# A change to a kernel

A Trainium2 kernel in Tile. Each change is traced through the code before it is run; then its result is given, and at the end why.

## The inputs

From the reference program:

~~~python
D_MODEL = 1024
BATCH = 1
SEQ = 256
DEPTH = 2
BRANCH_WIDTH = 512
N_BRANCHES = 3
SWA_Q_HEADS = 8
SWA_KV_HEADS = 2
SWA_GROUP = SWA_Q_HEADS // SWA_KV_HEADS
SWA_HEAD_DIM = BRANCH_WIDTH // SWA_Q_HEADS
WINDOW = 128
N_BUCKETS = 32
MAX_DISTANCE = 128
CONV_CHANNELS = BRANCH_WIDTH
CONV_WIDTH = 31
MLA_HEADS = 8
MLA_Q_RANK = 256
MLA_KV_RANK = 128
MLA_NOPE_DIM = 64
MLA_ROPE_DIM = 32
MLA_V_DIM = BRANCH_WIDTH // MLA_HEADS
ROPE_THETA = 10000.0
Q_BLOCK = 128
D_FF = 4 * D_MODEL
EPS = 1e-6
NEG_INF = -1e30
IN_SPLIT_SIZES = (
    SWA_Q_HEADS * SWA_HEAD_DIM,
    SWA_KV_HEADS * SWA_HEAD_DIM,
    SWA_KV_HEADS * SWA_HEAD_DIM,
    2 * CONV_CHANNELS,
    MLA_Q_RANK,
    MLA_KV_RANK,
    MLA_ROPE_DIM,
    N_BRANCHES * D_MODEL,
)
IN_COLS = sum(IN_SPLIT_SIZES)
IN_SPLIT_POINTS = tuple(sum(IN_SPLIT_SIZES[: i + 1]) for i in range(len(IN_SPLIT_SIZES) - 1))
DEPTH_2 = 1
GRID_W = 64
CTX_LEN = 256
H_RET = 4
RET_DK = 128
RET_DV = 128
RET_W = H_RET * RET_DV
def setup_inputs(seed=0):
    out = dict(first_inputs(seed))
    for name, value in second_inputs(seed + 1).items():
        if name != "x":
            out[name + "_2"] = value
    return out
def setup_inputs(seed=0):
    import zlib
    import numpy as np
    out = dict(_drawn_inputs(seed))
    spreads = {}
    factors = {'swa_sinks': 5.902,
     'g_q_norm': 4.025,
     'g_kv_norm': 3.303,
     'b_conv_ln': 3.579,
     'norm_mix_post_2': 4.203,
     'norm_ffn_post_2': 6.246,
     'gdn_a_log_2': 2.812,
     'ret_gn_w_2': 4.008,
     'gdn_norm_w_2': 4.677}
    for name, (base, spread) in spreads.items():
        noise = np.random.default_rng([zlib.crc32(name.encode()), seed]).standard_normal(out[name].shape)
        drawn = base * np.exp(spread * noise) if base else spread * noise
        out[name] = jnp.asarray(drawn.astype(out[name].dtype))
    for name, factor in factors.items():
        out[name] = (out[name] * factor).astype(out[name].dtype)
    return out
~~~

## The kernel

This version passes the check below. Parts that the changes do not touch are left out, as marked.

~~~python
import math
from collections import deque
from contextlib import ExitStack
import numpy as np
import concourse.bass as bass
import concourse.tile as tile
from concourse import mybir
F32 = mybir.dt.float32
F32R = mybir.dt.float32r
BF16 = mybir.dt.bfloat16
I32 = mybir.dt.int32
AF = mybir.ActivationFunctionType
# ... lines 13 to 15 left out
P = 128
D = 1024
S = 256
KD = D // P
# ... lines 20 to 24 left out
def _t5_thresholds():
    t = list(range(16))
# ... lines 27 to 29 left out
    for j in range(16, 32):
        t.append(int(n[np.argmax(large >= j)]))
    return t
NE = 64
# ... lines 34 to 39 left out
SHD = 2
TIERS = ((0, 128), (12, 64), (40, 32))
ORDER = (0, 2, 0, 0, 1, 1, 0, 1, 1, 0, 1, 2, 0, 1, 1, 2)
CST = {"cst3": ["iota", "r63", "glt", "lt3", "c63"], "cst": ["ident", "cols"], "cstm": ["mca", "mca2", "mband", "dup"],
       "cst2": ["le", "ge", "lt", "gt", "id32"] + [f"{a}{1 << i}" for i in range(5) for a in "lu"]
       + ["ropec", "ropes", "ip1", "rip", "dfw", "dbw", "cols2"]}
def _consts():
    c = {}
    i = np.arange(P)
    c["ident"] = np.eye(P)
# ... lines 50 to 60 left out
        same = r // (2 * s) == j // (2 * s)
# ... lines 62 to 83 left out
    cols = np.zeros((P, 8))
    cols[:, 0] = np.array([t5[j] for j in range(32)] * 4)
    cols[:, 1] = i
    cols[:, 2] = i % 64
    r = i % 64
    f = np.exp(np.float32(-math.log(10000.0)) * np.arange(16, dtype=np.float32) / np.float32(16)).astype(np.float32)
    cols[:, 3] = f[r % 16]
    cols[:, 4] = np.where(r < 32, 0.25, 0.0)
    cols[:, 5] = np.where(r < 32, PI / 2, 0.0)
    cols[:, 6] = np.where(r < 32, 1.0, np.where(r < 48, -1.0, 1.0))
    cols[:, 7] = i % 32
    c["cols"] = cols
    dup = np.zeros((P, P))
    for kk in range(64):
        dup[kk, 64 + kk % 32] = 1.0
        dup[kk, 96 + kk % 32] = 1.0
# ... lines 100 to 102 left out
        at = 0
# ... lines 104 to 114 left out
def _layout(inp):
# ... lines 116 to 128 left out
    at = 0
    for l in range(DEPTH):
        for n in VEC_L:
# ... lines 132 to 134 left out
            vec.append(m)
# ... lines 136 to 138 left out
        vec.append(m)
# ... lines 140 to 142 left out
        vec.append(m)
    voff["g_final"] = at
    vec.append(_cols(a["g_final"]))
# ... lines 146 to 166 left out
    vec, at = [], 0
    for n, m in (("c", _cols(a["c_2"][0])), ("c_ctx", _cols(a["c_ctx_2"])), ("b_mod", _cols(a["b_mod_2"][0])),
# ... lines 169 to 178 left out
        vec.append(m)
# ... lines 180 to 193 left out
    o["w_gu"] = np.ascontiguousarray(gu.transpose(0, 2, 1, 3)).reshape(NE, P, KD * 512)
    dn = a["w_down_2"][0].reshape(NE, 2, P, 2, 512)
    o["w_ed"] = np.ascontiguousarray(dn.transpose(0, 2, 3, 1, 4)).reshape(NE, P, 2048)
    return o, off, voff
class Kern:
    def __init__(self, tc, A, coff, voff, out, dbg=None):
        self.tc, self.nc, self.A, self.coff, self.voff, self.out = tc, tc.nc, A, coff, voff, out
        self.dbg = dbg
        self.mp = self.wlo = None
        self.es = ExitStack()
        self.pre = deque()
        self.scr = tc.nc.dram_tensor("scratch", (NE, P, 2), F32).ap()
    def dump(self, name, ap):
        if self.dbg is not None and name in self.dbg:
            self.nc.sync.dma_start(self.dbg[name], ap)
    @staticmethod
    def drain(*gens):
        for g in gens:
            for _ in g:
                pass
    @staticmethod
    def lockstep(*gens):
        gens = list(gens)
        while gens:
            for g in list(gens):
# ... lines 219 to 226 left out
    def merge(*streams):
        live = [[g, 0, n] for g, n in streams]
        while live:
# ... lines 230 to 234 left out
    def mm(self, out, l, r, start, stop):
        return self.nc.tensor.matmul(out, l, r, start=start, stop=stop)
    def mm3(self, out, L, R, n, start=True, stop=True):
        for k in range(n):
            for i, (l, r) in enumerate(((0, 0), (0, 1), (1, 0))):
                self.mm(out, L[l](k), R[r](k), start and i == 0 and k == 0, stop and i == 2 and k == n - 1)
    def act(self, out, in_, f, **kw):
        self.nc.scalar.activation(out, in_, f, **kw)
    def tt(self, out, a, b, op, eng=None):
        (eng or self.nc.vector).tensor_tensor(out, a, b, op)
    def ts(self, out, a, s1, op0, s2=None, op1=None, eng=None):
        e = eng or self.nc.vector
        if op1 is None:
            return e.tensor_scalar(out, a, s1, None, op0)
        return e.tensor_scalar(out, a, s1, s2, op0, op1)
    def stt(self, out, a, s, b, op0, op1):
        self.nc.vector.scalar_tensor_tensor(out, a, s, b, op0, op1)
    def split(self, hi, lo, src, lo_eng=None):
        self.act(hi, src, AF.Copy)
        self.tt(lo, src, hi.bitcast(F32), ALU.subtract, lo_eng)
# ... lines 255 to 260 left out
    def wload(self, src, n, pre=True):
        if pre and self.pre:
            return self.pre.popleft()
# ... lines 264 to 266 left out
        self.split(hi[:, :n], lo[:, :n], raw[:, :n], self.wlo)
        return hi[:, :n], lo[:, :n]
    def pd(self):
        return self.psd.tile([P, 512], F32, name="pd", tag="pd", bufs=3)
    def pm(self):
        return self.psm.tile([P, 512], F32, name="pm", tag="pm", bufs=4)
# ... lines 273 to 277 left out
    def c(self, name):
        part, o, n = self.coff[name]
        return self.cst[part][:, o:o + n]
    def setup(self, ctx, part, wctx):
# ... lines 282 to 296 left out
        for i in range(0, KD * S, 512):
            nc.sync.dma_start(x[:, i:i + 512], A["xT"][:, i:i + 512])
            if i < 1024 and part != "moe":
                self.pre.append(self.wload(A["w_q0"][i // 512], WCH, False))
        nc.scalar.dma_start(self.cst["cst"], A["cst"])
        self.ident = self.c("ident")
# ... lines 303 to 316 left out
    def rope_tables(self, ap):
        nc, cp, pq = self.nc, self.cp1, self.pq
        cols = self.c("cols")
        fr, ph, pi2, sg = cols[:, 3:4], cols[:, 4:5], cols[:, 5:6], cols[:, 6:7]
# ... lines 321 to 344 left out
    def t5_bias(self, tp):
# ... lines 346 to 348 left out
        first = tp.tile([P, 1], F32, name="first")
        th = self.c("cols")[:, 0:1]
        self.ts(first, th, 0.0, ALU.not_equal)
        dl = tp.tile([P, 8], F32, name="dl")
        self.ts(dl, rb[:, 1], first, ALU.mult)
# ... lines 354 to 366 left out
        for b in range(2):
            nk = 32 if b == 0 else 64
            ng = 4 * nk
            for h0 in range(0, nk, 16):
                n = tp.tile([P, 16, P], I32, name="n", bufs=2)
                self.tt(n, self.pq[:, None, b * P:(b + 1) * P].to_broadcast([P, 16, P]),
                        pk[:, b * 32 + h0:b * 32 + h0 + 16][:, :, None].to_broadcast([P, 16, P]),
                        ALU.subtract, nc.gpsimd)
                oh = tp.tile([P, 16, P], BF16, name="oh", bufs=2)
# ... lines 376 to 385 left out
    def rsqrt(self, src, n, scale, eps, sm=None):
# ... lines 387 to 392 left out
        for _ in range(3):
# ... lines 394 to 397 left out
    def rows(self, cols, dst):
        ps = self.pm()
        for t in range(2):
            self.mm(ps[:, t * P:(t + 1) * P], cols[:, t:t + 1].to_broadcast([P, P]), self.ident, True, True)
        self.act(dst, ps[:, :S], AF.Copy)
        return dst
    def rstd(self, sqs, n, name, dst=None):
        ps = self.pst_()
        for t in range(2):
            for k, sq in enumerate(sqs):
# ... lines 408 to 410 left out
    def rstd_rows(self, sqs, n, tmp):
        ps = self.pm()[:, 0:S]
        for k, sq in enumerate(sqs):
# ... lines 414 to 426 left out
    def dense_g(self, src, kt, nt, X, cb, m=P, kparts=1, per=1, pair=2):
        full = not isinstance(X, (tuple, list))
        ps = None
        for f in range(nt):
            if f % pair == 0:
                ps = self.pd()
# ... lines 433 to 456 left out
    def attend(self, mp, b, h0, score, evac, sink, vtok, vcol, Y):
# ... lines 458 to 466 left out
        st = mp.tile([P, 4, 4], F32, name="st", tag="st", bufs=2)
        nc.vector.tensor_reduce(st[:, 0], sc[:, :, :nk], AX.X, ALU.max)
        if sink is not None:
            sk = sink[:, h0:h0 + 4]
            self.tt(st[:, 0], st[:, 0], sk, ALU.max)
        self.ts(st[:, 1], st[:, 0], -1.0, ALU.mult)
        for h in range(4):
            self.act(sc[:, h, :nk], sc[:, h, :nk], AF.Exp, bias=st[:, 1, h:h + 1], accum_out=st[:, 2, h:h + 1])
        if sink is not None:
            self.tt(st[:, 0], sk, st[:, 0], ALU.subtract)
            self.act(st[:, 0], st[:, 0], AF.Exp)
            self.tt(st[:, 2], st[:, 2], st[:, 0], ALU.add)
        nc.vector.reciprocal(st[:, 3], st[:, 2])
        yield
        for h in range(4):
            self.act(sc[:, h, :nk], sc[:, h, :nk], AF.Copy, scale=st[:, 3, h:h + 1])
        pT = mp.tile([P, 2, 4, P], F32, name="pT", tag="pT", bufs=2)
        for kt in range(b + 1):
            ps = self.pm()
            for h in range(4):
                nc.tensor.transpose(ps[:, h * P:(h + 1) * P], sc[:, h, kt * P:(kt + 1) * P], self.ident)
            self.act(pT[:, kt], ps.rearrange("p (h q) -> p h q", h=4), AF.Copy)
            yield
        ps = self.pm()
# ... lines 491 to 498 left out
        self.split(Y[0][:, j:j + 2, b * P:(b + 1) * P], Y[1][:, j:j + 2, b * P:(b + 1) * P], o)
    def mix(self, l, XG, r):
        tp = lambda n: self.tc.tile_pool(name=f"{n}{l}", bufs=1, reuse_waits="tile")
        with tp("q") as qp:
            Q = self.queries(l, XG, r, qp)
# ... lines 504 to 520 left out
    def ff(self, l, XM, r, fp, res):
        for hf in range(2):
            H = self.hilo("H", 16, fp)
            def cb_up(f, ps, nf):
# ... lines 525 to 527 left out
                self.split(H[0][:, f:f + 2], H[1][:, f:f + 2], t)
            yield from self.dense_g(lambda i: self.A[f"w_up{l}"][hf * 16 + i], KD, 16, XM, cb_up)
            last = l == DEPTH - 1
            if hf:
                res["X"] = None if last else self.hilo("X", KD)
                res["acc"] = [self.acc_() for _ in range(2 if last else 1)]
            def cb_dn(f, ps, nf):
                t = self.ap.tile([P, 2, S], F32, name="bt", tag="bt", bufs=2)
                self.tt(t, self.two(ps), r[:, None, :].to_broadcast([P, 2, S]), ALU.mult)
# ... lines 537 to 548 left out
    def queries(self, l, XG, r, qp):
        nc, A, two = self.nc, self.A, self.two
        rb = r[:, None, :].to_broadcast([P, 2, S])
        qT = qp.tile([P, 4, S], F32, name="qT")
        kk = qp.tile([P, 2, S], F32, name="kk")
        vT = qp.tile([P, S], F32, name="vT")
        def cb_q(f, ps, nf):
# ... lines 556 to 558 left out
            for g in range(2):
                for hf in range(2):
                    self.tt(kk[hf * 64:(hf + 1) * 64, g, :], ps[g * 64:(g + 1) * 64, 0:S], r[g * 64:(g + 1) * 64], ALU.mult)
# ... lines 562 to 564 left out
        ps = self.pm()
        for t in range(2):
            nc.tensor.transpose(ps[:, t * P:(t + 1) * P], vT[:, t * P:(t + 1) * P], self.ident)
        self.act(vtok.rearrange("p a b -> p (a b)"), ps[:, :2 * P], AF.Copy)
        return r, rb, qT, kk, vtok
    def mixer(self, l, XG, Q, mp):
        nc, ap, A = self.nc, self.ap, self.A
        two = self.two
        r, rb, qT, kk, vtok = Q
# ... lines 574 to 590 left out
        def score_a(b, h, o):
            hp = (h % 2) * 64
            self.mm(o, qT[hp:hp + 64, h // 2, b * P:(b + 1) * P], kk[hp:hp + 64, h // 4, 0:P * (b + 1)], True, True)
# ... lines 594 to 606 left out
        def latents():
# ... lines 608 to 611 left out
            rq.append(self.rstd([sq[:, 0], sq[:, 1]], 256, f"rq{l}")[1])
# ... lines 613 to 616 left out
            self.split(C[0], C[1], cq)
# ... lines 618 to 626 left out
        def gates(n, gs, f):
            g = mp.tile([P, 2, S], F32, name="gb", tag="gb", bufs=NGB)
            gs.append(g)
            return gate(n, f, 2, g)
        def branch(n, Y, f, gate):
            def cb(_, ps, nf):
# ... lines 633 to 638 left out
                if n == 2:
                    self.split(M[0][:, f:f + 2], M[1][:, f:f + 2], m[:, f:f + 2])
# ... lines 641 to 645 left out
        def cb_uq(f, ps, nf):
            self.tt(qc[:, f:f + 2], two(ps), rq[0][:, None, :].to_broadcast([P, 2, S]), ALU.mult)
        def score_c(b, h, o):
            self.mm(o, qc[:, h, b * P:(b + 1) * P], kc[:, h, 0:P * (b + 1)], True, True)
        def evac_c(b, h, ps, dst):
            m = self.c("mca2" if b else "mca")
            self.tt(dst, ps, m[:, None, :].to_broadcast([P, 2, P * (b + 1)]), ALU.add)
        def latent():
# ... lines 654 to 658 left out
            self.act(kc[64:128], ps[64:128, None, 0:S].to_broadcast([64, 8, S]), AF.Copy)
            wk = self.wload(A[f"w_uk{l}"][0], 1024)
            for h0 in range(0, 8, 2):
                ps = self.pd()
# ... lines 663 to 668 left out
            vc.append(mp.tile([P, 4, S], F32, name="vc", tag="vc").rearrange("p (a b) t -> p a (b t)", a=2))
            for t in range(2):
                ps = self.pd()
# ... lines 672 to 685 left out
        ps = self.pm()
# ... lines 687 to 699 left out
        for j in range(4):
# ... lines 701 to 704 left out
            self.split(yb[0][:, j], yb[1][:, j], cv[:, j])
# ... lines 706 to 731 left out
    def modulation(self, js, mp):
        nc = self.nc
        for j in js:
            for hf in range(2):
                acc = [mp.tile([P, 512], F32, name=f"acc{a}", tag=f"acc{a}") for a in range(2 if j < 2 else 1)]
                for k in range(KD):
# ... lines 738 to 740 left out
                    for a, x in reversed(list(enumerate(acc))):
# ... lines 742 to 748 left out
                for a, x in enumerate(acc):
# ... lines 750 to 757 left out
        if 0 in js:
# ... lines 759 to 798 left out
    def tr4(self, dst, srcs, scale=None):
        ps = self.pm()
        for i, x in enumerate(srcs):
            self.nc.tensor.transpose(ps[:, i * P:(i + 1) * P], x, self.ident)
# ... lines 803 to 809 left out
    def rope2(self, dst, ps, f, scale, pool):
        C, Sn = (self.c(n)[:, None, :].to_broadcast([P, 2, S]) for n in ("ropec", "ropes"))
# ... lines 812 to 832 left out
        ps = self.pst_()
# ... lines 834 to 841 left out
    def state_features(self, X, base, pool, rope, F):
# ... lines 843 to 869 left out
        F["be"] = base.tile([P, 2, 8], F32, name="be")
        def cb_ab(f, ps, nf):
# ... lines 872 to 874 left out
            for t in range(2):
                self.nc.tensor.transpose(pt[:, t * 16:(t + 1) * 16], ab[:, t * P:(t + 1) * P], self.ident[0:16, 0:16])
# ... lines 877 to 880 left out
    def gdn_gates(self, p3, la, be, pool):
# ... lines 882 to 886 left out
        self.tt(x, p3[:, :, 0:8], self.v("2dtb", None, 0, 8)[:, None, :].to_broadcast([P, 2, 8]), ALU.add)
# ... lines 888 to 901 left out
        self.stt(la, e, -1.0, al[:, None, :].to_broadcast([P, 2, 8]), ALU.mult, ALU.mult)
    def b4(self, x):
        return x[:, :, None].to_broadcast([P, 4, P])
# ... lines 905 to 917 left out
    def gdn_prep(self, F, d, n, pool, kk, qk, G):
        nc = self.nc
        la, be = F["la"][:, n, d * 4:d * 4 + 4], F["be"][:, n, d * 4:d * 4 + 4]
        tri = self.c("ge" if d else "le")
        gp = self.pm()
        for h in range(4):
            self.mm(gp[:, h * P:(h + 1) * P], la[:, h:h + 1].to_broadcast([P, P]), tri, True, True)
# ... lines 925 to 934 left out
        G["egl"], G["tail"], G["neb"], G["be"], G["eg"] = gc[:, 2], gc[:, 3], gc[:, 4], be, gc[:, 5]
# ... lines 936 to 942 left out
        self.tt(T, E, kk, ALU.mult)
# ... lines 944 to 951 left out
        m4 = lambda name, p=slice(0, P): self.c(name)[p, None, :].to_broadcast([p.stop - p.start, 4, 32])
        b32 = [slice(i, i + 32) for i in range(0, P, 32)]
        X, Y, C = (pool.tile([P, 4, 32], F32, name=n, tag=n, bufs=2) for n in ("iX", "iY", "iC"))
# ... lines 955 to 964 left out
        for s in (2, 4, 8, 16):
# ... lines 966 to 971 left out
            yp = self.pm()
            for h in range(4):
                for a in b32:
                    self.mm(yp[a, h * 32:(h + 1) * 32], C[a, h], Y[a, h], True, True)
            self.tt(Y, Y, q4(yp[:, 0:P]), ALU.subtract)
# ... lines 977 to 980 left out
        B = slice(64 * d, 64 * d + 64)
# ... lines 982 to 1000 left out
        A = slice(64 - B.start, 128 - B.start)
# ... lines 1002 to 1013 left out
    def gdn_step(self, F, G, n, s_old, s_new, pool, o):
# ... lines 1015 to 1029 left out
        if s_new is not None:
            sp = self.pm()
            vt = pool.tile([P, 4, P], F32, name="vt", tag="gr", bufs=2)
            self.tt(vt, vn, self.b4(G["tail"]), ALU.mult, self.nc.gpsimd)
# ... lines 1034 to 1055 left out
    def context(self, c2):
        nc, A = self.nc, self.A
        tp = lambda n: self.tc.tile_pool(name=n, bufs=1, reuse_waits="tile")
        with tp("cb") as base:
            with tp("c1") as pool:
                X = self.hilo("Xc", KD, pool)
                cT = [pool.tile([P, 4, S], F32, name="cT", tag="fT", bufs=2) for _ in range(2)]
                for i, x in enumerate(cT):
# ... lines 1064 to 1070 left out
                for _ in range(PAD):
# ... lines 1072 to 1091 left out
    def gdn_preps(self, F, pool, out, G):
        def chunk(n):
            K = F["gkT"][:, :, n * P:(n + 1) * P]
            M = [(None, None)] * 2
            for i, m in enumerate((("gt", "lt"), ("le", "ge"))[:1 + out]):
# ... lines 1097 to 1103 left out
                for d in range(2):
                    self.tt(M[i][d], ks, self.c(m[d])[:, None, :].to_broadcast([P, 4, P]), ALU.mult, self.nc.gpsimd)
# ... lines 1106 to 1110 left out
    def dump_states(self):
        for i, a in enumerate("rg"):
            for d, b in enumerate("fb"):
                self.dump(f"init_{a}{b}", self.S[i][d].rearrange("p h e -> p (h e)"))
    def head_norm(self, o, mean, pool):
        st = pool.tile([P, 8], F32, name="hn", tag="hn", bufs=2)
        o8 = o.rearrange("p t h e -> p (t h) e")
        b = lambda x: x[:, :, None].to_broadcast([P, 8, P])
        if mean:
            self.nc.vector.tensor_reduce(st, o8, AX.X, ALU.add)
            self.ts(st, st, -1.0 / P, ALU.mult)
            self.tt(o8, o8, b(st), ALU.add)
# ... lines 1123 to 1134 left out
        ps = self.pst_()
# ... lines 1136 to 1151 left out
    def mixer2(self, r1, r12, rffn):
        nc, A, two, x = self.nc, self.A, self.two, self.xT
        tp = lambda n: self.tc.tile_pool(name=n, bufs=1, reuse_waits="tile")
        with tp("mb") as base:
# ... lines 1156 to 1161 left out
            X = self.hilo("X", KD)
            with tp("m1") as pool:
# ... lines 1164 to 1188 left out
                for n in range(2):
                    sl = slice(n * P, (n + 1) * P)
# ... lines 1191 to 1196 left out
                    for d in range(2):
                        q = pool.tile([P, 4, P], F32, name="rqd", tag="rqd", bufs=2)
                        self.tt(q, F["rqT"][:, :, sl], self.rQ[d], ALU.mult, nc.gpsimd)
                        qd.append(q)
# ... lines 1201 to 1208 left out
            with tp("m2") as pool:
                G = {}
                new = [pool.tile([P, 4, P], F32, name=f"sg{d}", tag=t, bufs=1) for d, t in enumerate(("kkmgt", "kkmlt"))]
# ... lines 1212 to 1230 left out
    def logits_x(self):
# ... lines 1232 to 1235 left out
        ps = self.pm()
        for k in range(KD):
            self.mm(ps[:, 128:192], self.f_b[:, k:k + 1].to_broadcast([P, P]), wr[:, k], k == 0, k == KD - 1)
# ... lines 1239 to 1246 left out
    def mix_out(self, X, ro, go, rg, gz, gates, pool, rffn, wr, lx):
        nc, A, two, x = self.nc, self.A, self.two, self.xT
        gates.append(pool.tile([P, 8, S], F32, name="gates1"))
# ... lines 1250 to 1252 left out
        for o, w, g, nm in ((ro, "2gn_w", rg, "yr"), (go, "2gdn_w", gz, "yg")):
            y = self.hilo(nm, 4, pool)
            for h in range(4):
                ps = self.pm()
                for t in range(2):
                    nc.tensor.transpose(ps[:, t * P:(t + 1) * P], o[:, t, h], self.ident)
                t = pool.tile([P, S], F32, name="yt", tag="yt", bufs=2)
                self.stt(t, ps[:, 0:S], self.v(w, None, h), g[:, h], ALU.mult, ALU.mult)
                self.split(y[0][:, h], y[1][:, h], t)
            Y.append(y)
# ... lines 1263 to 1265 left out
        for b in range(2):
            def cbm(f, ps, nf, b=b):
# ... lines 1268 to 1274 left out
                self.split(M[0][:, f:f + 2], M[1][:, f:f + 2], mm_[:, f:f + 2])
# ... lines 1276 to 1283 left out
        def cbo(f, ps, nf):
# ... lines 1285 to 1301 left out
            else:
                last.extend(t)
        self.dense(lambda i: A["w_o2"][i], KD, KD, M, cbo, pair=1)
        acc = [self.pst_()] + [self.pm()] * 2
        for i in range(3):
            for t in range(2):
                c = slice(t * P, (t + 1) * P)
# ... lines 1309 to 1332 left out
        with self.tc.issue_after(sc.ins):
            for k in range(0, KD, 2):
                o = og[:, k:k + 2]
                e = nc.gpsimd if k >= KPOOL else nc.vector
                self.tt(o, o, r1[:, None, :].to_broadcast([P, 2, S]), ALU.mult, e)
                self.tt(x[:, k:k + 2], x[:, k:k + 2], o, ALU.add, e)
        self.dump("xm", x.rearrange("p k t -> p (k t)"))
    def moe(self, r):
        tc = self.tc
        with ExitStack() as es:
            pool = lambda n: tc.tile_pool(name=n, bufs=1, reuse_waits="tile")
            self.rp = es.enter_context(tc.tile_pool(name="ring", bufs=1, side="right", reuse_waits="tile"))
# ... lines 1345 to 1348 left out
            X = self.y().bitcast(F32).rearrange("p i (k s) -> p (i k) s", k=4)
            with pool("moea") as a:
# ... lines 1351 to 1353 left out
                with tc.issue_after(self.ranked):
                    down = self.shared(X, a)
            with pool("moeb") as b:
                self.mb = b
                self.experts(down)
# ... lines 1359 to 1361 left out
        t = self.rp.tile([P, WCH], F32, name="ring", tag="ring", bufs=NRING)
        self.nc.sync.dma_start(t[:, :src.shape[-1]], src)
        return t[:, :src.shape[-1]]
    def ffn_input(self, r, X):
        x = self.xT
        for k in range(0, KD, 2):
            self.tt(X[:, k:k + 2], x[:, k:k + 2], r[:, None, :].to_broadcast([P, 2, S]), ALU.mult, self.nc.gpsimd if k >= KPOOL else None)
# ... lines 1369 to 1371 left out
            for t in range(2):
                for j in range(2):
                    c = (t * 2 + j) * P
                    self.nc.tensor.transpose(ps[:, c:c + P], X[:, k + j, t * P:(t + 1) * P], self.ident)
            hi, lo = (self.tok[:, i, :, k * P:(k + 2) * P] for i in range(2))
            self.split(hi, lo, ps.rearrange("p (t f) -> p t f", t=2))
    def route(self, rt):
        nc, mp = self.nc, self.mp
        s = self.sc
        b = rt.tile([P, 2, NE], F32, name="biased")
        self.tt(b, s, self.v("2rbias", None, 0, NE)[:, None, :].to_broadcast([P, 2, NE]), ALU.add)
# ... lines 1383 to 1393 left out
        for t in range(2):
            o = gs[:, t, None, :].to_broadcast([P, 8, 8])
            m = gs[:, t, :, None].to_broadcast([P, 8, 8])
            self.tt(c1[:, t], o, m, ALU.is_gt)
            self.tt(c2[:, t], o, m, ALU.is_equal)
# ... lines 1399 to 1405 left out
        for t in range(2):
            g8 = lambda x: x[:, t].rearrange("p (g e) -> p g e", g=8)
            bc = lambda x: x[:, t, :, None].to_broadcast([P, 8, 8])
# ... lines 1409 to 1421 left out
        ps = self.pm()
# ... lines 1423 to 1437 left out
        self.ts(perm, self.c("iota")[0:NE, 0:NE], pos, ALU.is_equal)
        po = self.pm()
        self.mm(po[0:1, 0:NE], self.c("cols")[0:NE, 1:2], perm, True, True)
# ... lines 1441 to 1444 left out
        at = [(j, 128) for j in range(PRE + 1)] + [t for t in TIERS[1:]]
        for i, (j, n) in enumerate(at):
# ... lines 1447 to 1450 left out
        slot = rt.tile([P, 2, NE], F32, name="slot")
# ... lines 1452 to 1461 left out
        for x in (slot, w):
            pt = self.pm()
            for t in range(2):
                nc.tensor.transpose(pt[0:NE, t * P:(t + 1) * P], x[:, t], self.ident)
            y = rt.tile([NE, S], F32, name="swT", tag="swT", bufs=2)
            self.act(y, pt[0:NE, 0:S], AF.Copy)
            swT.append(y)
        pt = self.pm()
        self.mm(pt[0:NE, 256:512], perm, swT[0], True, True)
        self.slT = mp.tile([NE, S], BF16, name="slT")
        self.act(self.slT, pt[0:NE, 256:512], AF.Copy)
        for t in range(2):
            self.mm(pt[:, t * NE:(t + 1) * NE], swT[0][:, t * P:(t + 1) * P], perm, True, True)
            self.mm(pt[:, 128 + t * NE:128 + (t + 1) * NE], swT[1][:, t * P:(t + 1) * P], perm, True, True)
        self.sl = mp.tile([P, 2, NE], F32, name="sl")
        self.act(self.sl.rearrange("p t e -> p (t e)"), pt[:, 0:128], AF.Copy)
        self.ws = mp.tile([P, 2, NE], F32, name="ws")
        nc.vector.tensor_copy(self.ws.rearrange("p t e -> p (t e)"), pt[:, 128:256])
        self.w3 = mp.tile([P, 3, 2, NE], BF16, name="w3")
        rest = self.ws
        for i in range(3):
            nc.vector.tensor_copy(self.w3[:, i], rest)
            if i < 2:
                nr = rt.tile([P, 2, NE], F32, name="wr", tag="wr", bufs=2)
                self.tt(nr, rest, self.w3[:, i], ALU.subtract)
                rest = nr
        self.idb = mp.tile([NE, NE], BF16, name="idb")
        self.act(self.idb, self.ident[0:NE, 0:NE], AF.Copy)
        self.ranked = ranked.ins
        self.dump("sl", self.sl.rearrange("p t e -> p (t e)"))
        self.dump("ws", self.ws.rearrange("p t e -> p (t e)"))
    def shared(self, X, pool):
        hs = self.mp.tile([P, 2, S], F32, name="hs")
        def cb(f, ps, nf):
            t = pool.tile([P, S], F32, name="st", tag="st", bufs=2)
            self.act(t, ps[:, 0:S], AF.Tanh, scale=0.5)
            self.stt(t, t, 1.0, ps[:, 0:S], ALU.add, ALU.mult)
            self.stt(hs[:, f // 2], t, 0.5, ps[:, S:2 * S], ALU.mult, ALU.mult)
        self.dense(lambda i: self.A["w_sh"][i], KD, 4, X, cb)
        def down(hf):
            wd = self.ring(self.A["w_shd"][hf])
            for t in range(2):
                ps = self.pm()
                for k in range(2):
                    self.mm(ps, hs[:, k, t * P:(t + 1) * P], wd[:, k * 512:(k + 1) * 512], k == 0, k == 1)
                self.add_out(t, hf, ps)
        return [lambda hf=hf: down(hf) for hf in range(2)]
    def y(self):
        return self.mp.tile([P, 2, D], F32R, name="y", tag="y", bufs=3)
    def xg(self):
        return self.mp.tile([P, KD, S], F32, name="xg", tag="xg", bufs=2)
    def gather(self, j0, n):
        ns = S // n
        st = {"j0": j0, "ns": ns}
        def onehot():
            st["x"] = self.xg()
            st["P"] = self.mb.tile([P, 2, S], F32R, name="oh", tag="oh", bufs=2)
            for t in range(2):
                self.tt(st["P"][:, t].rearrange("p (e s) -> p e s", e=n), self.c("iota")[:, None, 0:ns].to_broadcast([P, n, ns]),
                        self.sl[:, t, j0:j0 + n][:, :, None].to_broadcast([P, n, ns]), ALU.is_equal)
            st["Pb"] = self.mb.tile([P, 2, S], BF16, name="ohb", tag="ohb", bufs=2)
            self.act(st["Pb"], st["P"].bitcast(F32), AF.Copy)
        def part(k):
            ps = self.pm()
            for j in range(2):
                for i in range(2):
                    for t in range(2):
                        self.mm(ps[:, j * S:(j + 1) * S], self.tok[:, i, t, (k + j) * P:(k + j + 1) * P], st["P"][:, t],
                                i == 0 and t == 0, i == 1 and t == 1)
            self.act(st["x"][:, k:k + 2], self.two(ps), AF.Copy)
        return st, [onehot] + [lambda k=k: part(k) for k in range(0, KD, 2)]
    def expert(self, U, i):
        j = U["js"][i]
        if j < PRE:
            return slice(j, j + 1)
        if i not in U["reg"]:
            U["reg"][i] = self.nc.values_load(self.ids[0:1, j:j + 1], engines=[mybir.EngineType.SP], min_val=0, max_val=NE - 1,
                                              skip_runtime_bounds_check_because="a permutation of 0..63")
        return bass.ds(U["reg"][i], 1)
    def expert_w(self, name, e, c):
# ... lines 1542 to 1631 stand in the diff
        self.stt(t, t, 1.0, ps[:, 0:S], ALU.add, ALU.mult)
        self.ts(t, t, w, ALU.mult, 0.5, ALU.mult)
        h = self.mb.tile([P, S], F32, name="h", tag="h", bufs=2)
        self.tt(h, t, ps[:, S:2 * S], ALU.mult)
        return h
    def add_out(self, t, hf, ps):
        o = self.macc[:, t, hf * 512:(hf + 1) * 512]
        if (t, hf) in self.out_set:
            self.tt(o, o, ps, ALU.add)
        else:
            self.out_set.add((t, hf))
            self.act(o, ps, AF.Copy)
    def scatter(self, units):
        def part(t, hf):
            ps = self.pm()
            o = slice(hf * 512, (hf + 1) * 512)
            for m, U in enumerate(units):
                for i in range(2):
                    self.mm(ps, U["PT"][:, t * P:(t + 1) * P], U["y"][:, i, o], m == 0 and i == 0, m == len(units) - 1 and i == 1)
            self.add_out(t, hf, ps)
        return [lambda t=t, hf=hf: part(t, hf) for t in range(2) for hf in range(2)]
    def overflow(self):
        nc, tc, mp, mb = self.nc, self.tc, self.mp, self.mb
        flag = nc.values_load(self.ids[0:1, NE:NE + 1], min_val=0, max_val=512,
                              skip_runtime_bounds_check_because="a count of tokens")
        with tc.If(flag > 0):
            wo = mb.tile([P, 2, NE], F32, name="wo")
            for t in range(2):
                for (a, n), b in zip(TIERS, [t[0] for t in TIERS[1:]] + [NE]):
                    self.ts(wo[:, t, a:b], self.sl[:, t, a:b], 1.0 * n, ALU.is_ge)
            self.tt(wo, wo, self.ws, ALU.mult)
            sd = self.scr
            nc.sync.dma_start(sd.rearrange("e p t -> p t e"), wo)
            X = self.y().bitcast(F32).rearrange("p i (k s) -> p (i k) s", k=4)
            for k in range(KD):
                ps = self.pm()
                for i in range(2):
                    for t in range(2):
                        c = i * S + t * P
                        nc.tensor.transpose(ps[:, c:c + P], self.tok[:, i, t, k * P:(k + 1) * P].bitcast(F32), self.ident)
                self.act(X[:, k], ps[:, 0:S], AF.Copy)
                self.tt(X[:, k], X[:, k], ps[:, S:2 * S], ALU.add)
            with tc.For_i(0, NE, 1) as j:
                r = nc.values_load(self.ids[0:1, bass.ds(j, 1)], engines=[mybir.EngineType.SP], min_val=0, max_val=NE - 1,
                                   skip_runtime_bounds_check_because="a permutation of 0..63")
                e = bass.ds(r, 1)
                wc = mb.tile([P, 2], F32, name="wc2", tag="wc2", bufs=2)
                nc.sync.dma_start(wc, sd[bass.ds(j, 1)].rearrange("e p t -> (e p) t"))
                gu = [self.pd() for t in range(2)]
                for c in range(4):
                    w = self.expert_w("w_gu", e, c)
                    for kk in range(2):
                        k = 2 * c + kk
                        for t in range(2):
                            self.mm(gu[t], X[:, k, t * P:(t + 1) * P], w[:, kk * 512:(kk + 1) * 512], k == 0, k == KD - 1)
                hT = mb.tile([P, 2, S], F32, name="hTo")
                for t in range(2):
                    h = self.swiglu(gu[t], wc[:, t:t + 1])
                    ps = self.pm()
                    for k in range(2):
                        nc.tensor.transpose(ps[:, k * P:(k + 1) * P], h[:, k * P:(k + 1) * P], self.ident)
                    self.act(hT[:, :, t * P:(t + 1) * P], ps[:, 0:S].rearrange("p (k s) -> p k s", k=2), AF.Copy)
                for hf in range(2):
                    o = slice(hf * 512, (hf + 1) * 512)
                    w = self.expert_w("w_ed", e, hf)
                    for t in range(2):
                        ps = self.pm()
                        for k in range(2):
                            self.mm(ps, hT[:, k, t * P:(t + 1) * P], w[:, k * 512:(k + 1) * 512], k == 0, k == 1)
                        self.tt(self.macc[:, t, o], self.macc[:, t, o], ps, ALU.add)
            self.norm_out()
    def final_rows(self):
        self.gr = self.y().bitcast(F32)[:, 0]
        self.xt = self.xg().rearrange("p (t k) s -> p t (k s)", t=2)
        def gain(hf):
            ps = self.pm()
            for k in range(4):
                self.mm(ps[:, k * P:(k + 1) * P], self.g2[:, hf * 4 + k:hf * 4 + k + 1].to_broadcast([P, P]), self.ident, True, True)
            self.act(self.gr[:, hf * 512:(hf + 1) * 512], ps, AF.Copy)
        def x(t, hf):
            ps = self.pm()
            for k in range(4):
                self.nc.tensor.transpose(ps[:, k * P:(k + 1) * P], self.xT[:, hf * 4 + k, t * P:(t + 1) * P], self.ident)
            self.act(self.xt[:, t, hf * 512:(hf + 1) * 512], ps, AF.Copy)
        return [lambda hf=hf: gain(hf) for hf in range(2)] + [lambda t=t, hf=hf: x(t, hf) for t in range(2) for hf in range(2)]
    def norm_out(self):
        for t in range(2):
            st = self.mb.tile([P, 2], F32, name="fst", tag="fst", bufs=2)
            for hf in range(2):
                h = slice(hf * 512, (hf + 1) * 512)
                self.act(self.pd(), self.macc[:, t, h], AF.Square, accum_out=st[:, hf:hf + 1])
                self.tt(self.o[:, t, h], self.macc[:, t, h], self.gr[:, h], ALU.mult)
            self.tt(st[:, 0:1], st[:, 0:1], st[:, 1:2], ALU.add)
            r = self.rsqrt(st[:, 0:1], 1, 1.0 / D, EPS)
            for hf in range(2):
                h = slice(hf * 512, (hf + 1) * 512)
                self.stt(self.o[:, t, h], self.o[:, t, h], r, self.xt[:, t, h], ALU.mult, ALU.add)
                self.nc.sync.dma_start(self.out[0, t * P:(t + 1) * P, h], self.o[:, t, h])
    def run(self, part=None):
        nc, tc, A = self.nc, self.tc, self.A
        tp = lambda n: tc.tile_pool(name=n, bufs=1, reuse_waits="tile")
        with ExitStack() as ctx:
# ... lines 1734 to 1737 left out
            with wctx:
                if part != "moe":
# ... lines 1740 to 1756 left out
                    st = c2.tile([P, 2, 2, 4, P], F32, name="S", tag="S")
                    self.S = [[st[:, i, d] for d in range(2)] for i in range(2)]
                    self.rD, *self.rQ = [c2.tile([P, 4, P], F32, name=n, tag=f"t{i}") for i, n in enumerate(("rD", "rQ0", "rQ1"))]
# ... lines 1760 to 1769 left out
                else:
# ... lines 1771 to 1778 left out
                    cols = self.rstd([acc], D, "rffn", rffn)[0]
                    lx = self.logits_x()[1]
                    for t in range(2):
                        self.stt(self.sc[:, t], lx[:, t], cols[:, t:t + 1], lx[:, 2], ALU.mult, ALU.add)
# ... lines 1783 to 1804 left out
~~~

## The check

Each version is built for the chip and then run in the instruction-level simulator with its race detector on. The run must end, and the outputs must be finite and agree with the reference within bounds. A version can fail by a data race, a semaphore race, a deadlock, NaN or inf, wrong values, a read of memory that it has not written, or a refusal by the build. The simulator fills memory that was never written with NaN and refuses most reads of bytes that still belong to an earlier tile. Tile gives a tile its slot at its first write; tiles of one tag take their slots in the order in which the code first writes them, while other ready work may be reordered; a deadlock over slots is found when the kernel is built. The race detector takes semaphore waits and drains, with what follows from them, as order. Queue order serves between TensorE's matmuls and transposes, except in the row-tile case below; on another engine it does not order a compute instruction's write after an earlier compute instruction's read, whatever the distance. It also counts as data races, when nothing orders them, two engines on one PSUM bank and 32-partition quadrant, reads included; two matmuls from different row tiles of one tiling mode into one bank and quadrant; and two Pool instructions in which different Q7 cores both read or both write the same 16 partitions, the cores being counted from each operand's start partition. A wait on an engine's compute instruction covers its earlier compute instructions. Most reads of SBUF or PSUM bytes last written under another tensor's name are refused, padding included.

## Change 1, to the kernel above

~~~diff
--- before.py
+++ after.py
@@ -1542,90 +1542,103 @@
         return self.ring(self.A[name][e, :, c * WCH:(c + 1) * WCH].rearrange("e p c -> (e p) c"))
     def experts(self, first):
         tiers = [list(range(a, b, 256 // n)) for (a, n), b in zip(TIERS, [t[0] for t in TIERS[1:]] + [NE])]
-        order = []
+        groups = []
         for i in ORDER:
-            order.append((tiers[i].pop(0), 256 // TIERS[i][1]))
-        todo, tail, pend = deque(), deque(), []
-        def pump():
-            if tail:
-                tail.popleft()()
-            if todo:
-                todo.popleft()()
-        nxt = self.gather(*order[0])
-        todo.extend(nxt[1])
-        for g, (j0, n) in enumerate(order):
-            while todo:
-                todo.popleft()()
-            if g == SHD:
-                tail.extend(first)
-            if g == len(order) - 1:
-                tail.extend(self.final_rows())
-            st = nxt[0]
-            if g + 1 < len(order):
-                nxt = self.gather(*order[g + 1])
-                todo.extend(nxt[1])
-            nu = n // 2
-            for u in range(2):
-                U = {"js": list(range(j0 + u * nu, j0 + (u + 1) * nu)), "st": st, "s0": u * P, "reg": {}, "ps": self.pd()}
-                m = P // nu
-                for c in range(4):
-                    ws = [self.expert_w("w_gu", self.expert(U, i), c) for i in range(nu)]
-                    for kk in range(2):
-                        k = 2 * c + kk
-                        for i, w in enumerate(ws):
-                            s0 = U["s0"] + i * m
-                            self.mm(U["ps"][i * m:(i + 1) * m], st["x"][:, k, s0:s0 + m], w[:, kk * 512:(kk + 1) * 512], k == 0, k == KD - 1)
-                    pump()
-                    if nu == 1 or c % 2:
-                        pump()
-                    if nu == 4:
-                        pump()
-                tail.extend(self.tail(U))
-                pend.append(U)
-                if len(pend) == 2:
-                    tail.extend(self.scatter(pend))
-                    pend = []
-        while tail:
-            tail.popleft()()
+            groups.append((tiers[i].pop(0), 256 // TIERS[i][1]))
+        with self.tc.manual_schedule(engines={mybir.EngineType.PE}):
+            st, steps = self.gather(*groups[0])
+            for f in steps:
+                f()
+            units = []
+            todo, extra, out = deque(), deque(), deque()
+            def group(g, st):
+                j0, n = groups[g]
+                nu = n // 2
+                for u in range(2):
+                    units.append({"js": list(range(j0 + u * nu, j0 + (u + 1) * nu)), "st": st, "s0": u * P, "reg": {}})
+            group(0, st)
+            self.slots(units[0])
+            for i in range(2 * len(groups)):
+                U = units[i]
+                g, second = divmod(i, 2)
+                if not second and g + 1 < len(groups):
+                    st, steps = self.gather(*groups[g + 1])
+                    group(g + 1, st)
+                    todo.extend(steps)
+                if i == 2 * SHD:
+                    extra.extend(first)
+                if i == 2 * len(groups) - 4:
+                    extra.extend(self.final_rows())
+                self.gate_up(U)
+                self.hidden(U)
+                for _ in range(2 if second else 3):
+                    if todo:
+                        todo.popleft()()
+                if i + 1 < len(units):
+                    self.slots(units[i + 1])
+                self.turn(U)
+                for _ in range(2):
+                    if out:
+                        out.popleft()()
+                    if extra:
+                        extra.popleft()()
+                for hf in range(2):
+                    self.down(U, hf)
+                if second:
+                    out.extend(self.scatter(units[i - 1:i + 1]))
+            while out:
+                out.popleft()()
         self.o = self.xg().rearrange("p (t k) s -> p t (k s)", t=2)
         self.norm_out()
-    def tail(self, U):
+    def gate_up(self, U):
+        U["ps"] = self.pd()
+        n = len(U["js"])
+        m = P // n
+        for c in range(4):
+            ws = [self.expert_w("w_gu", self.expert(U, i), c) for i in range(n)]
+            for kk in range(2):
+                k = 2 * c + kk
+                for i, w in enumerate(ws):
+                    s0 = U["s0"] + i * m
+                    self.mm(U["ps"][i * m:(i + 1) * m], U["st"]["x"][:, k, s0:s0 + m], w[:, kk * 512:(kk + 1) * 512], k == 0, k == KD - 1)
+    def slots(self, U):
         nc, mp, n = self.nc, self.mb, len(U["js"])
         m = P // n
-        def onehot():
-            ps = self.pm()
-            j = U["js"][0]
-            for i in range(n):
-                self.mm(ps[i * m:(i + 1) * m, 0:S], self.idb[:, j + i:j + i + 1].to_broadcast([NE, m]), self.slT, True, True)
-            U["PT"] = mp.tile([P, S], F32R, name="PT", tag="PT", bufs=4)
-            c = {1: 1, 2: 2, 4: 7}[n]
-            self.ts(U["PT"], ps[:, 0:S], self.c("cols")[:, c:c + 1], ALU.is_equal)
-            q = ps[:, S:S + n]
-            for i in range(3):
-                for t in range(2):
-                    self.mm(q, U["st"]["Pb"][:, t, U["s0"]:U["s0"] + P], self.w3[:, i, t, j:j + n], i == 0 and t == 0, i == 2 and t == 1)
-            U["w"] = mp.tile([P, 1], F32, name="wc", tag="wc", bufs=3)
-            for i in range(n):
-                r = slice(i * m, (i + 1) * m)
-                nc.vector.tensor_copy(U["w"][r], q[r, i:i + 1])
-        def act():
-            U["h"] = self.swiglu(U["ps"], U["w"])
-        def trans():
-            ps = self.pm()
-            for k in range(2):
-                nc.tensor.transpose(ps[:, k * P:(k + 1) * P], U["h"][:, k * P:(k + 1) * P], self.ident)
-            U["hT"] = mp.tile([P, 2, P], F32, name="hT", tag="hT", bufs=2)
-            self.act(U["hT"].rearrange("p k s -> p (k s)"), ps[:, 0:S], AF.Copy)
+        ps = self.pm()
+        j = U["js"][0]
+        for i in range(n):
+            self.mm(ps[i * m:(i + 1) * m, 0:S], self.idb[:, j + i:j + i + 1].to_broadcast([NE, m]), self.slT, True, True)
+        U["PT"] = mp.tile([P, S], F32R, name="PT", tag="PT", bufs=5)
+        c = {1: 1, 2: 2, 4: 7}[n]
+        self.ts(U["PT"], ps[:, 0:S], self.c("cols")[:, c:c + 1], ALU.is_equal)
+        q = ps[:, S:S + n]
+        for i in range(3):
+            for t in range(2):
+                self.mm(q, U["st"]["Pb"][:, t, U["s0"]:U["s0"] + P], self.w3[:, i, t, j:j + n], i == 0 and t == 0, i == 2 and t == 1)
+        U["w"] = mp.tile([P, 1], F32, name="wc", tag="wc", bufs=3)
+        for i in range(n):
+            r = slice(i * m, (i + 1) * m)
+            nc.vector.tensor_copy(U["w"][r], q[r, i:i + 1])
+    def hidden(self, U):
+        U["h"] = self.swiglu(U["ps"], U["w"])
+    def turn(self, U):
+        ps = self.pm()
+        for k in range(2):
+            self.nc.tensor.transpose(ps[:, k * P:(k + 1) * P], U["h"][:, k * P:(k + 1) * P], self.ident)
+        U["hT"] = self.mb.tile([P, 2, P], F32, name="hT", tag="hT", bufs=2)
+        self.act(U["hT"].rearrange("p k s -> p (k s)"), ps[:, 0:S], AF.Copy)
+    def down(self, U, hf):
+        n = len(U["js"])
+        m = P // n
+        if hf == 0:
             U["y"] = self.y()
-        def down(hf):
-            yp = self.pm()
-            ws = [self.expert_w("w_ed", self.expert(U, i), hf) for i in range(n)]
-            for k in range(2):
-                for i, w in enumerate(ws):
-                    self.mm(yp[i * m:(i + 1) * m], U["hT"][:, k, i * m:(i + 1) * m], w[:, k * 512:(k + 1) * 512], k == 0, k == 1)
-            o = slice(hf * 512, (hf + 1) * 512)
-            self.split(U["y"][:, 0, o], U["y"][:, 1, o], yp)
-        return [onehot, act, trans] + [lambda hf=hf: down(hf) for hf in range(2)]
+        yp = self.pm()
+        ws = [self.expert_w("w_ed", self.expert(U, i), hf) for i in range(n)]
+        for k in range(2):
+            for i, w in enumerate(ws):
+                self.mm(yp[i * m:(i + 1) * m], U["hT"][:, k, i * m:(i + 1) * m], w[:, k * 512:(k + 1) * 512], k == 0, k == 1)
+        o = slice(hf * 512, (hf + 1) * 512)
+        self.split(U["y"][:, 0, o], U["y"][:, 1, o], yp)
     def swiglu(self, ps, w):
         t = self.mb.tile([P, S], F32, name="tg", tag="tg", bufs=2)
         self.act(t, ps[:, 0:S], AF.Tanh, scale=0.5)
~~~

### Trace

1. The diff, in order.
- `experts`: the `pump()` queues go. A fixed order per unit replaces them, inside `manual_schedule(engines={PE})`, which by its name pins TensorE to written order. It touches tags `xg` (bufs 2), `y` (3), `oh`/`ohb` (2), `pm` (4), `pd` (3) and `ring`.
- `final_rows()` is queued at `i == 2 * len(groups) - 4`, no longer at the last group.
- `gate_up`: the same matmuls with no pump between chunks.
- `slots`: the old `onehot`, run one unit ahead; `PT` bufs 4 to 5; `wc` stays at 3.
- `hidden`, `turn`, `down`: split out; `U["y"] = self.y()` moves into `down` at `hf == 0`.

2. Counts. TIERS gives starts 0..10 step 2 (6 groups), 12..36 step 4 (7) and 40..56 step 8 (3). ORDER has six 0s, seven 1s and three 2s. So there are 16 groups, 32 units, i = 0..31, and `final_rows()` is called at i = 28 (g = 14, first unit).

3. Are gather steps done in time? Each gather has 5 steps: onehot and parts k = 0, 2, 4, 6. At i = 0, gather(1) is queued and 3 steps pop; at i = 1 the other 2 pop. `slots(units[2])` follows in i = 1 and reads `Pb` and `P` of group 1, written at i = 0. `gate_up(units[2])` at i = 2 reads `st["x"]`, fully written by then. The pattern holds up to gather(15) at i = 28 and 29. `units[i+1]` exists, as `group(g + 1, st)` runs at the even i before.

4. `oh`/`ohb`. `Pb` of group g is last read in `slots(units[2g+1])` at i = 2g. `Pb` of g+2 is first written at i = 2g+2, after that reader. Two slots suffice.

5. `PT` and `wc`. PT(u) is written at i = u−1. For odd i, `scatter(units[i-1:i+1])` yields 4 parts, popped two at i+1 and two at i+2. Take units 0 and 1: PT0 is written before the loop, PT1 at i = 0, PT2 at 1, PT3 at 2, PT4 at 3 in `slots`, ahead of the last two parts reading PT0. Five are live and `bufs=5` covers it. PT5 at i = 4 takes a slot whose readers were written at i = 3. `wc(u)` is read in `hidden` at i = u, before `slots` writes `wc(u+1)`, so in written order one is live of three.

6. Tag `y` in steady state. y0 is written at i = 0, y1 at 1, y2 in `down` at i = 2. At i = 3 the last two scatter parts of (0, 1) pop before `down(U3)`, so y3 finds a slot whose readers precede it. Three slots are exactly used: at each even i ≥ 2, y(i−2), y(i−1) and y(i) are live together. There is no spare. The `X = self.y()` of `moe` is read by `self.dense` in `shared`, written before `experts`.

7. Tag `xg` at the end. At i = 28 the order is: `extra.extend(self.final_rows())`, `gate_up(U28)` reading x14, gather(15) writing x15 into the slot of x13, last read at i = 27. The six extras pop two per trip: gain(0), gain(1) at i = 28; x(0,0), x(0,1) at i = 29; x(1,0), x(1,1) at i = 30. All are consumed. `self.xt` is first written at i = 29 by `self.act(self.xt[:, t, ...], ps, AF.Copy)`, after `gate_up(U29)`, the last reader of x14. That slot frees. `self.o` is written in `norm_out` after `gate_up(U31)` releases x15. This tag closes.

8. Tag `y` at the end. `self.gr = self.y().bitcast(F32)[:, 0]` is a `y` tile, first written in `gain` by `self.act(self.gr[...], ps, AF.Copy)` at i = 28, and last read in `norm_out` by `self.tt(self.o[:, t, h], self.macc[:, t, h], self.gr[:, h], ALU.mult)`, and again in `overflow`. It holds a slot from i = 28 to the end. Does that leave enough?
- Entering i = 28: y26 and y27 are live; scatter(26, 27) was queued at the end of i = 27 with 4 parts. y24 and y25 had their last readers at i = 27.
- i = 28 pops: part(0,0), gain(0), part(0,1), gain(1). `gr` takes the third slot.
- `down(U28, 0)`: `U["y"] = self.y()`, first written by `self.split(U["y"][:, 0, o], U["y"][:, 1, o], yp)`. Slots hold y26, y27, gr. y28 needs y26 or y27 released.
- Both are still read by part(1,0) and part(1,1): `self.mm(ps, U["PT"][:, t * P:(t + 1) * P], U["y"][:, i, o], ...)`, popped only at i = 29.

9. Can those two parts run before y28 is written? In written TensorE order they follow `down(U28, 0)`, `down(U28, 1)`, `gate_up(U29)`, gather(15) parts k = 4 and 6, `slots(U30)`, `turn(U29)`. The Trainium skill, page "PSUM — Partial Sum Buffer", states that matmuls start and complete in program order, so with the order pinned nothing passes a blocked matmul. Count `pm` tiles:
- `down(U28, 0)`: tile 1, held, its reader `split` waits for the y28 slot.
- `down(U28, 1)`: tile 2, held likewise.
- Two `pm` slots remain, if the later users can be evacuated. Gather part k = 4 is evacuated by `self.act(st["x"][:, k:k + 2], ...)`, `slots(U30)` by VectorE, `turn(U29)` by ScalarE.

10. So `pm` alone does not close a cycle at i = 28 and 29. Only TensorE is pinned, and other ready work may be reordered, so ScalarE and VectorE can take these later instructions ahead of the blocked split. `hidden(U29)` needs `tg` and `h` slots (bufs 2) and `turn(U29)` an `hT` slot beside hT28, whose matmuls have run. part(1,0) and part(1,1) then use the two free `pm` slots in turn, y26 and y27 release, y28 is written, tiles 1 and 2 free. y29 takes the other slot. This point resolves by reordering.

11. The same shortage at i = 30. Slots hold gr, y28, y29. scatter(28, 29) pops two parts at i = 30 and two at i = 31. `down(U30, 0/1)` hold two `pm` tiles waiting for y30. On TensorE there follow `gate_up(U31)`, `turn(U31)` (one `pm`, freed by ScalarE), and the two parts, each freed by `add_out` on VectorE. y28 and y29 release; y30 and y31 take them. `while out` then runs scatter(30, 31) with gr, y30, y31 live. With reordering this also resolves.

12. `ring` during the stall: `down` weights are released by their matmuls, which run, so `gate_up(U29)` and `gate_up(U31)` get slots. Per chunk up to 4 tiles are live; NRING is left out. `pm` tile 1 being held while later `pm` tiles are written needs slots given from a free pool, which is how Tile allocates.

13. Values. `gate_up` groups for n = 2, 4 sit in separate quadrants with their own `start`. In `slots`, the `q` group starts after the onehot matmuls and clears bits only; TensorE write against the VectorE read in one bank is serialized by Tile. `add_out` first writes: part(0,0), (0,1) at i = 2, (1,·) at i = 3, before `first` at 2·SHD = 4. Growth is 1 KiB per partition for `PT`. The definition of `manual_schedule` is not among the printed lines.

14. Weighing. No race, unwritten read or wrong index was found. The riskiest new access is the write of y28 (and y30) with `gr` holding a `y` slot; it is closed by part(1,0) and part(1,1) reaching TensorE through the two free slots of `bufs=4` in `pm`. Should ScalarE or VectorE be held in written order there, a slot deadlock follows at build. The forecast is a pass, with deadlock the main alternative.

Verdict before the run: it passes the check (chance of passing: 57 in 100).

### Result

The version passed the check. It also gave the right result on a Trainium2 chip.

## Why change 1 passed

A near version deadlocked:

~~~text
DeadlockException: Deadlock detected!
Tile PT_17431 (needed by I-17432, InstTensorScalarPtr from kernel.py::248) is waiting for a slot of tag 'PT' (without tag= or offset=, a tile's tag is its name) of pool 'moeb' (bufs=4); all of that tag's slots are held by PT_16971, PT_17032, PT_17110, PT_17257.
Tile oh_17937 (needed by I-17938, InstTensorTensor from kernel.py::244) is waiting for a slot of tag 'oh' (without tag= or offset=, a tile's tag is its name) of pool 'moeb' (bufs=2); all of that tag's slots are held by oh_17524, oh_17730.
[cut]
~~~

From that version to this one:

~~~diff
--- before.py
+++ after.py
@@ -1609,5 +1609,5 @@
         for i in range(n):
             self.mm(ps[i * m:(i + 1) * m, 0:S], self.idb[:, j + i:j + i + 1].to_broadcast([NE, m]), self.slT, True, True)
-        U["PT"] = mp.tile([P, S], F32R, name="PT", tag="PT", bufs=4)
+        U["PT"] = mp.tile([P, S], F32R, name="PT", tag="PT", bufs=5)
         c = {1: 1, 2: 2, 4: 7}[n]
         self.ts(U["PT"], ps[:, 0:S], self.c("cols")[:, c:c + 1], ALU.is_equal)
~~~

`slots` now runs one unit ahead while `scatter` lags, so more `PT` tiles are live at once. PT0 is written before the loop, PT1 to PT4 at i = 0 to 3. At i = 3, `self.slots(units[i + 1])` writes PT4 before `out.popleft()()` pops part(1,0) and part(1,1) of units 0 and 1, which still read `U["PT"]`. Five tiles are live, and `bufs=5` supplies the fifth.

The near version had `bufs=4`. Its message shows PT_17431 waiting with all four slots held, likely PT4 behind PT0 to PT3. By the code, the slot frees only through the scatter matmuls. On TensorE these stand behind the `q` matmuls of the same `slots`, which write `ps[:, S:S + n]`, the bank that the blocked `self.ts(U["PT"], ps[:, 0:S], ...)` reads. Two engines on one bank and quadrant collide (the Trainium skill, "PSUM — Partial Sum Buffer"), so Tile likely orders `q` after that read, and TensorE is pinned to written order. The `oh` wait is likely a consequence.

The rule, from code and message: with TensorE pinned, a slot shortage deadlocks when a TensorE instruction ahead of the releasing readers depends on the blocked write. The `y` shortage at i = 28 and 30 stands in the passing version; it blocks only `split`, holds two of four `pm` slots, and TensorE still reaches the scatter parts.

The trace in hindsight. Step 5 decided it: five `PT` tiles live at i = 3, covered by `bufs=5`; the near version confirms the count. It did not show that four would close a cycle through the `q` matmuls, and step 14 ranked the `y` shortage above it.

Step 3 is false in one detail: `slots` reads `Pb` of its group but not `P`. `st["P"]` is read by the `act` that fills `Pb` and by the gather parts. The order it derived still holds, since one `onehot` step writes both.

Steps 1, 9 and 10 rested on a guess from the name `manual_schedule`, whose definition is not printed; step 12 rested on the left-out NRING. With the slot counts above, the pass implies that ScalarE and VectorE work was taken past the blocked `split` of y28 and y30, and that `ring` had enough slots. The pass does not show that TensorE is pinned, but the near version's deadlock fits it.

To carry over. When a change pins TensorE to written order and moves a producer ahead or a consumer later, count the live tiles of each tag at every first write. Where the count exceeds `bufs`, check whether any TensorE instruction written before the releasing readers depends on the blocked write, through data, a shared PSUM bank or a slot that the blocked work holds.
